# A change to a kernel

A Trainium2 kernel in Tile for eight cores. Each change is traced through the code before it is run; then its result is given, and at the end why.

## The inputs

From the reference program:

~~~python
D_MODEL = 1024
BATCH = 1
SEQ = 256
DEPTH = 2
HEAD_DIM = 64
N_Q_HEADS = 16
N_KV_HEADS = 4
GROUP = N_Q_HEADS // N_KV_HEADS
WINDOW = 128
BLOCK = 128
ROT_DIM = HEAD_DIM // 4
ROPE_THETA = 500000.0
Q_WIDTH = N_Q_HEADS * HEAD_DIM
KV_WIDTH = N_KV_HEADS * HEAD_DIM
D_RNN = 1024
RNN_BLOCKS = 16
RNN_BW = D_RNN // RNN_BLOCKS
CONV_WIDTH = 4
LRU_C = 8.0
POOL_WINDOWS = (2, 4, 8, 16)
N_POOL_GROUPS = len(POOL_WINDOWS)
D_POOL = 1024
POOL_GW = D_POOL // N_POOL_GROUPS
N_BRANCHES = 3
D_FF = 4 * D_MODEL
EPS = 1e-6
NEG_INF = -1e30
D_IN = Q_WIDTH + 2 * KV_WIDTH + 2 * D_RNN + D_POOL + N_BRANCHES * D_MODEL
SPLITS = tuple(np.cumsum([Q_WIDTH, KV_WIDTH, KV_WIDTH, D_RNN, D_RNN, D_POOL]).tolist())
kernel_name = "hybrid_swa_rglru_pool_gated_block"
_drawn_inputs = setup_float32
def setup_float32(seed: int = 0) -> dict:
    key = jax.random.key(0)
    ks = jax.random.split(key, 24)
    f32 = jnp.float32
    def nrm(k, shape, fan_in):
        return jax.random.normal(k, shape, f32) * (fan_in ** -0.5)
    def gain(k, shape):
        return 1.0 + 0.05 * jax.random.normal(k, shape, f32)
    L = DEPTH
    a0 = jax.random.uniform(ks[11], (L, D_RNN), f32, 0.9, 0.999)
    return {
        "x": jax.random.normal(ks[0], (BATCH, SEQ, D_MODEL), f32),
        "norm_mix_pre": gain(ks[1], (L, D_MODEL)),
        "norm_mix_post": gain(ks[2], (L, D_MODEL)),
        "w_in": nrm(ks[3], (L, D_MODEL, D_IN), D_MODEL),
        "attn_sinks": 0.5 * jax.random.normal(ks[4], (L, N_Q_HEADS), f32),
        "w_attn_br": nrm(ks[5], (L, Q_WIDTH, D_MODEL), Q_WIDTH),
        "conv_w": nrm(ks[6], (L, CONV_WIDTH, D_RNN), CONV_WIDTH),
        "conv_b": 0.01 * jax.random.normal(ks[7], (L, D_RNN), f32),
        "w_rg_a": nrm(ks[8], (L, RNN_BLOCKS, RNN_BW, RNN_BW), RNN_BW),
        "b_rg_a": 0.01 * jax.random.normal(ks[9], (L, D_RNN), f32),
        "w_rg_i": nrm(ks[10], (L, RNN_BLOCKS, RNN_BW, RNN_BW), RNN_BW),
        "b_rg_i": 0.01 * jax.random.normal(ks[12], (L, D_RNN), f32),
        "lru_lambda": jnp.log(a0) - jnp.log1p(-a0),
        "w_rnn_br": nrm(ks[13], (L, D_RNN, D_MODEL), D_RNN),
        "w_pool_groups": nrm(ks[14], (L, N_POOL_GROUPS, POOL_GW, POOL_GW), POOL_GW),
        "pool_scale": gain(ks[15], (L, D_POOL)),
        "w_pool_br": nrm(ks[16], (L, D_POOL, D_MODEL), D_POOL),
        "w_out": nrm(ks[17], (L, D_MODEL, D_MODEL), D_MODEL),
        "norm_mlp_pre": gain(ks[18], (L, D_MODEL)),
        "norm_mlp_post": gain(ks[19], (L, D_MODEL)),
        "w_mlp_up": nrm(ks[20], (L, D_MODEL, D_FF), D_MODEL),
        "w_mlp_down": nrm(ks[21], (L, D_FF, D_MODEL), D_FF),
    }
def setup_float32(seed=0):
    import zlib
    import numpy as np
    out = dict(_drawn_inputs(seed))
    spreads = {}
    factors = {'attn_sinks': 4.217, 'conv_b': 4.258, 'b_rg_a': 62.322, 'b_rg_i': 39.283}
    for name, (base, spread) in spreads.items():
        noise = np.random.default_rng([zlib.crc32(name.encode()), seed]).standard_normal(out[name].shape)
        drawn = base * np.exp(spread * noise) if base else spread * noise
        out[name] = __import__('jax').numpy.asarray(drawn.astype(out[name].dtype))
    for name, factor in factors.items():
        out[name] = (out[name] * factor).astype(out[name].dtype)
    return out
def setup_inputs():
    return {k: jnp.asarray(v).astype(jnp.bfloat16) for k, v in setup_float32(0).items()}
~~~

## The kernel

This version passes the check below. Parts that the changes do not touch are left out, as marked.

~~~python
import numpy as np
from concourse import mybir, bass
ALL = ("core_a", "core_b", "hbm")
A = mybir.AluOpType
F = mybir.ActivationFunctionType
AX = mybir.AxisListType
BF = mybir.dt.bfloat16
F32 = mybir.dt.float32
I32 = mybir.dt.int32
EPS = 1e-6
def input_shard_spec():
    return {
        "conv_w": (None, None, ALL),
        "conv_b": (None, ALL),
        "w_rg_a": (None, ALL, None, None),
        "b_rg_a": (None, ALL),
        "w_rg_i": (None, ALL, None, None),
        "b_rg_i": (None, ALL),
        "lru_lambda": (None, ALL),
        "w_attn_br": (None, None, ALL),
        "w_rnn_br": (None, None, ALL),
        "w_pool_br": (None, None, ALL),
# ... lines 23 to 29 left out
def _consts():
# ... lines 31 to 38 left out
    cb = np.concatenate([ident, mprev, mprev, mcur, mcur, sel], 1).astype(ml_dtypes.bfloat16)
    bs = (p[:, None] % 16 == p[None, :] % 16).astype(np.float32)
    em = ((p[:, None] < 16) & (p[:, None] == np.arange(16)[None, :])).astype(np.float32)
    inv = 500000.0 ** (-np.arange(0, 16, 2, dtype=np.float32) / np.float32(16))
    ang = np.arange(256, dtype=np.float32)[:, None] * inv[None, :].astype(np.float32)
    cos, sin = np.cos(ang), np.sin(ang)
    rope = np.stack([cos, cos, sin, -sin], 1).reshape(2, 128, 4, 8).transpose(1, 0, 2, 3).reshape(128, 64)
    cf = np.concatenate([ident, bs, em, rope], 1).astype(np.float32)
    bm = np.zeros((4, 128, 3, 128), np.float32)
    t = np.arange(256)
    for g, w in enumerate((2, 4, 8, 16)):
        d = t[None, :] - t[:, None]
        m = ((d >= 0) & (d < w)) / np.minimum(t + 1, w)[None, :] - np.eye(256)
        bm[g, :, 0] = m[:128, :128]
        bm[g, :, 1] = m[:128, 128:]
        bm[g, :, 2] = m[128:, 128:]
    return cb, cf, bm.reshape(512, 384).astype(ml_dtypes.bfloat16)
class LT:
    def __init__(self, S, pool, tag, cap, shape, dtype, name):
        self.S, self.pool, self.tag, self.cap = S, pool, tag, cap
        self.shape, self.dtype, self.name = shape, dtype, name
        self.t = None
        self.left = 0
        self.slot_free = 0.0
        self.acc = []
    def __getitem__(self, i):
        return self.t[i]
    def alloc(self):
        if self.t is None:
            self.t = self.pool.tile(self.shape, self.dtype, name=self.name, tag=self.tag, bufs=self.cap)
class Op:
    __slots__ = ("i", "eng", "cost", "fn", "deps", "succ", "xfer", "paced", "tiles", "new", "start", "end",
                 "ready", "prio", "ndep", "gate", "ins", "boost", "out", "send")
LAT = {("PE", "PE"): 5, ("DVE", "DVE"): 130, ("ACT", "ACT"): 190, ("POOL", "POOL"): 105}
PRE, POST = 420, 340
LPRE, LPOST, QPRE = 750, 1000, 2300
WINDOW, BIAS = 150, 4000
PASSES, SLOP = 8, 200
WARM0, COLD, FILL, FGAP, DUTY = 1500, 6000, 270, 100, 0.62
class Sched:
    def __init__(self):
        self.ops = []
        self.state = {}
        self.n = 0
        self.held = []
        self.bias = 0
    def tile(self, pool, name, shape, dtype, tag=None, cap=1):
        self.n += 1
        return LT(self, pool, tag or name, cap, shape, dtype, f"{name}_{self.n}")
    def op(self, eng, cost, fn, r=(), w=(), xfer=0, paced=False, after=(), boost=0, send=False):
        o = Op()
        o.i, o.eng, o.cost, o.fn, o.xfer, o.paced = len(self.ops), eng, cost, fn, xfer, paced
        o.boost, o.send = boost + self.bias, send
        o.succ, o.gate, o.ins = [], None, None
        o.out = next((k[0] if isinstance(k, tuple) else k for k in w), None)
        deps = set(after)
        tiles = []
        def split(k):
            t, sub = k if isinstance(k, tuple) else (k, None)
            return (t if isinstance(t, LT) else id(t)), sub
        for k in r:
            t, sub = split(k)
            if t not in tiles:
                tiles.append(t)
            st = self.state.setdefault(t, {})
            for s, (wr, rd) in st.items():
                if s is None or sub is None or s == sub:
                    deps.update(wr)
            st.setdefault(sub, ([], []))[1].append(o)
        for k in w:
            t, sub = split(k)
            if t not in tiles:
                tiles.append(t)
            st = self.state.setdefault(t, {})
            for s, (wr, rd) in st.items():
                if s is None or sub is None or s == sub:
                    deps.update(wr)
                    deps.update(rd)
            if sub is None:
                st.clear()
            st[sub] = ([o], [])
        for t in tiles:
            if isinstance(t, LT) and t.tag == "ps":
                deps.update(p for p in t.acc if p.eng != eng)
                t.acc.append(o)
        deps.discard(o)
        o.deps = deps
        for d in deps:
            d.succ.append(o)
        o.tiles = [t for t in tiles if isinstance(t, LT)]
        for t in o.tiles:
            t.left += 1
        self.ops.append(o)
        return o
    def lat(self, a, b):
        if a == b:
            return LAT.get((a, b), 0)
        return 200 if a == "PE" else 110
    def once(self, avoid):
        window = WINDOW
        ops = self.ops
        for o in ops:
            for t in o.tiles:
                t.left, t.slot_free = 0, 0.0
        for o in ops:
            for t in o.tiles:
                t.left += 1
        for t in self.held:
            t.left += 1
        for o in reversed(ops):
            tail = max((s.prio for s in o.succ), default=0)
            own = o.cost
            if o.xfer:
                own = (PRE + POST if o.send else o.cost + LPRE + LPOST) + o.xfer
            o.prio = tail + own + 100
        free, slots, dma = {}, {}, 0.0
        active = {}
        remaining = set(ops)
        for o in ops:
            o.ndep = len(o.deps)
        ready = [o for o in ops if o.ndep == 0]
        order = []
        while remaining:
            best = None
            cand = []
            for o in ready:
                st = free.get(o.eng, 0.0)
                for d in o.deps:
                    st = max(st, d.ready + (self.lat(d.eng, o.eng) if not d.xfer else 0))
                ok = True
                for t in o.tiles:
                    if t.slot_free is not None and t not in active:
                        key = (id(t.pool), t.tag)
                        used = slots.setdefault(key, [])
                        if len(used) < t.cap:
                            continue
                        done = [u for u in used if u.left == 0]
                        if not done:
                            ok = False
                            break
                        st = max(st, min(u.slot_free for u in done) + 60)
                if not ok:
                    continue
                if o.paced:
                    st = max(st, dma - LPRE - 600)
                    moved = True
                    while moved:
                        moved = False
                        f = max(dma, st + o.cost + LPRE)
                        for a, b in avoid:
                            if f < b and f + o.xfer > a:
                                st = max(st + 1, b - o.cost - LPRE)
                                moved = True
                                break
                cand.append((st, o))
            if not cand:
                raise RuntimeError("stuck: " + str([(o.i, o.eng, [t.name for t in o.tiles]) for o in ready][:10]))
            m = min(c[0] for c in cand)
            st, o = max((c for c in cand if c[0] <= m + window), key=lambda c: (c[1].prio + c[1].boost, -c[0], -c[1].i))
            o.start, o.end = st, st + o.cost
            o.ready = o.end
            if o.xfer:
                if o.send:
                    f = max(dma, st + PRE)
                    o.ready = f + o.xfer + POST
                else:
                    f = max(dma, o.end + (QPRE if o.eng == "POOL" else LPRE))
                    o.ready = f + o.xfer + LPOST
                dma = f + o.xfer
            free[o.eng] = o.end
            for t in o.tiles:
                if t not in active:
                    key = (id(t.pool), t.tag)
                    used = slots.setdefault(key, [])
                    if len(used) >= t.cap:
                        done = [u for u in used if u.left == 0]
                        used.remove(min(done, key=lambda u: u.slot_free))
                    used.append(t)
                    active[t] = True
                t.left -= 1
                t.slot_free = max(t.slot_free, o.ready if o.send else o.end)
            ready.remove(o)
            remaining.discard(o)
            for s in o.succ:
                s.ndep -= 1
                if s.ndep == 0:
                    ready.append(s)
            order.append(o)
        self.order = order
        self.span = max(o.ready for o in order)
        return self.span
    def plan(self):
        avoid, best = [], None
        for it in range(PASSES):
            span = self.once(avoid)
            if best is None or span < best[0]:
                best = (span, avoid)
            avoid = sorted((o.start + PRE - SLOP, o.start + PRE + o.xfer) for o in self.ops if o.send)
        self.once(best[1])
        order = self.order
        order.sort(key=lambda o: (o.start, o.i))
        comp = sorted((o for o in order if o.eng in ("PE", "DVE", "ACT")), key=lambda o: o.end)
        ends = [o.end for o in comp]
        from bisect import bisect_right
        for o in order:
            if o.paced and o.start > 9000:
                j = bisect_right(ends, o.start) - 1
                while j >= 0 and comp[j].start >= o.start:
                    j -= 1
                o.gate = comp[j] if j >= 0 else None
    def warm(self, fn):
        pe = sorted((o for o in self.order if o.eng == "PE"), key=lambda o: o.start)
        extra, t = [], WARM0
        hist = []
        for o in pe + [None]:
            lim = o.start if o is not None else t
            if t < WARM0 < lim:
                t = WARM0
            while t >= WARM0:
                c = 440 if t < COLD else FILL
                if t + c + FGAP > lim:
                    break
                recent = sum(b - max(a, t - 3413) for a, b in hist if b > t - 3413)
                if recent > DUTY * 3413:
                    t += 100
                    continue
                f = Op()
                f.i, f.eng, f.cost, f.fn, f.tiles, f.gate, f.ins = -1, "PE", c, fn, [], None, None
                f.start, f.end = t, t + c
                f.out, f.xfer = None, 0
                hist.append((t, t + c))
                extra.append(f)
                t += c
            if o is not None:
                hist.append((o.start, o.end))
                t = max(t, o.end)
        self.order = sorted(self.order + extra, key=lambda o: (o.start, o.i))
        self.nfill = len(extra)
    def emit(self, gate):
        for o in self.order:
            for t in o.tiles:
                t.alloc()
            o.ins = o.fn()
            if o.gate is not None:
                gate(o.ins, o.gate.ins)
def kernel(tc, ins, outs):
    nc = tc.nc
    PE, DVE, ACT, POOL, SP = nc.tensor, nc.vector, nc.scalar, nc.gpsimd, nc.sync
    G = [list(range(8))]
# ... lines 288 to 294 left out
    def gate(dma, on):
        tc.add_manual_dep(dma.ins, on.ins.name,
                          mybir.DependencyInfo(mybir.DependencyClass.Sync, mybir.DependencyReason.DATA),
                          reason="paced load")
    from contextlib import ExitStack
    with ExitStack() as es:
# ... lines 301 to 304 left out
        S = Sched()
        op = S.op
        def ct(name, shape, dt, tag=None):
            return S.tile(cpool, name, shape, dt, tag=tag)
        def wt(name, shape, dt, cap=2):
            return S.tile(work, name, shape, dt, cap=cap)
        def pt_(name, shape=(128, 512), dt=F32):
            return S.tile(psum, name, list(shape), dt, tag="ps", cap=8)
        U, RSB, OB, HB, PB, RR1, RR2, UM, FIN = {}, {}, {}, {}, {}, {}, {}, {}, {}
        shared = []
        for l in range(2):
            for h in range(2):
                for nm, d in (("u", U), ("um", UM), ("ob", OB), ("hb", HB), ("pb", PB), ("ra", RR1), ("rb", RR2)):
                    if nm == "u" and l == 0:
                        continue
                    d[l, h] = rpool.tile([128, 8, 128], BF, name=f"{nm}{l}{h}")
                    shared.append(d[l, h][:])
        for h in range(2):
            RSB[1, h] = rpool.tile([128, 8, 16], F32, name=f"rsb1{h}")
            shared.append(RSB[1, h][:])
            FIN[h] = rpool.tile([128, 8, 128], BF, name=f"fin{h}")
            shared.append(FIN[h][:])
        NSEM = len(shared)
        cc = es.enter_context(tc.collective(replica_groups=G, shared_outs=shared, sems=NSEM))
        semi = iter(cc.sems)
        def send(dst, src, xfer=728, **kw):
            def f():
                s = next(semi)
                inc = cc.remote_dma_broadcast_einops(dst[:], src[:], remote_sem=s, **kw)
                cc.wait_inc(s, inc, acquire=[dst[:]])
            op("POOL", 100, f, r=[src], w=[dst], xfer=xfer, send=True)
        def ag(dst, src, xfer=728):
            send(dst, src, xfer, repeat="R p f -> S p R f")
        def a2a(dst, src):
            send(dst, src, rearrange="R (S t) (e f) -> S (e t) R f", sizes=dict(S=8, e=8))
        pid = [None]
        def P():
            if pid[0] is None:
                pid[0] = SP.partition_id()
            return pid[0]
        def PQ():
            P()
            if len(pid) == 1:
                pid.append(pid[0] // 2)
            return pid[1]
        def load2(t, sub, dst, src, xfer, cost, paced, boost=0):
            n = 2 if paced else 1
            for i in range(n):
                k = slice(8 // n * i, 8 // n * (i + 1))
                load((t, (sub, i)), lambda k=k: dst()[:, k, :], lambda k=k: src()[:, k, :], xfer / n, cost=cost, paced=paced, boost=boost)
        def load(key, dst, src, xfer, eng="SP", cost=420, paced=False, after=(), boost=0):
            e = {"SP": SP, "ACT": ACT, "POOL": POOL}[eng]
            return op(eng, cost, lambda: e.dma_start(out=dst(), in_=src()), w=[key], xfer=xfer, paced=paced, after=after, boost=boost)
        BIG = 1000000
        W = {}
        w_in = ins["w_in"]
        def cols(l, c0, n, k0=0, k1=8):
            return w_in[l].rearrange("(k p) c -> p k c", p=128)[:, k0:k1, bass.ds(c0, n)]
        ident_t = ct("identb", [128, 128], BF)
        load(ident_t, lambda: ident_t[:], lambda: id_d[:, :], 100, "ACT", boost=BIG)
        rows0 = ct("rows0", [16, 128], BF)
        load(rows0, lambda: rows0[:], lambda: ins["norm_mix_pre"][:, :].rearrange("l (e f) -> (l e) f", f=128), 23, "ACT", boost=BIG - 1)
        lamr = ct("lamr", [2, 128], BF)
        load(lamr, lambda: lamr[:], lambda: ins["lru_lambda"][:, :], 5, "ACT", boost=BIG - 2)
        ropet = ct("ropet", [128, 64], F32)
        load(ropet, lambda: ropet[:], lambda: rope_d[:, :], 182, "ACT", boost=BIG - 3)
        X = {}
        for h in range(2):
            X[h] = wt("tokrow", [128, 1024], BF)
            load(X[h], lambda h=h: X[h][:], lambda h=h: ins["x"][0, 128 * h:128 * h + 128, :], 790, boost=BIG - 12.5 * h)
        def load_in1(l, paced):
            t = W["qkv", l] = ct(f"wqkv{l}", [128, 8, 256], BF, tag="wqkv")
            b = BIG - 10 if l == 0 else 0
            load2(t, None, lambda: t[:, :, 0:128], lambda: cols(l, P() * 128, 128), 1456, 1500 if l == 0 else 600, paced, b)
            load((t, 1), lambda: t[:, :, 128:192], lambda: cols(l, PQ() * 64 + 1024, 64), 728, cost=600, paced=paced, boost=b - 1)
            load((t, 2), lambda: t[:, :, 192:256], lambda: cols(l, PQ() * 64 + 1280, 64), 728, cost=600, paced=paced, boost=b - 2)
            t2 = W["xr", l] = ct(f"wxr{l}", [128, 8, 128], BF, tag="wxr")
            load2(t2, None, lambda: t2[:], lambda: cols(l, P() * 128 + 1536, 128), 1456, 600, paced, b - 3)
        def load_in2(l, paced):
            b = BIG - 20 if l == 0 else 0
            t2 = W["pp", l] = ct(f"wpp{l}", [128, 8, 256], BF, tag="wpp")
            for i in range(2):
                load((t2, i), lambda i=i: t2[:, 4 * i:4 * i + 4, :], lambda i=i: cols(l, PQ() * 256 + 3584, 256, 4 * i, 4 * i + 4), 780, cost=600, paced=paced, boost=b)
            t = W["yr", l] = ct(f"wyr{l}", [128, 8, 128], BF, tag="wyr")
            load2(t, None, lambda: t[:], lambda: cols(l, P() * 128 + 2560, 128), 1456, 600, paced, b - 1)
        def load_in3(l, paced):
            bb = BIG - 30 if l == 0 else 0
            t = W["g", l] = ct(f"wg{l}", [128, 8, 384], BF, tag="wg")
            for b in range(3):
                load2(t, b, lambda b=b: t[:, :, 128 * b:128 * b + 128], lambda b=b: cols(l, P() * 128 + 4608 + 1024 * b, 128), 1456, 600, paced, bb - b)
        def load_br(l, paced):
            for nm in ("w_pool_br", "w_attn_br", "w_rnn_br"):
                t = W[nm, l] = ct(f"{nm}{l}", [128, 8, 128], BF)
                load2(t, None, lambda t=t: t[:], lambda nm=nm: ins[nm][l].rearrange("(k p) c -> p k c", p=128), 1456, 420, paced)
            t3 = W["out", l] = ct(f"wout{l}", [128, 1024], BF)
            load(t3, lambda: t3[:], lambda: ins["w_out"][l], 770, cost=420, paced=paced)
        def load_ud(l, paced):
            t = W["up", l] = ct(f"wup{l}", [128, 8, 512], BF)
            src = ins["w_mlp_up"][l].rearrange("(k p) c -> p k c", p=128)
            for i in range(4):
                load((t, i), lambda i=i: t[:, 2 * i:2 * i + 2, :], lambda i=i: src[:, 2 * i:2 * i + 2, :], 790, paced=paced)
            t2 = W["down", l] = ct(f"wdn{l}", [128, 4, 1024], BF)
            src2 = ins["w_mlp_down"][l].rearrange("(k p) c -> p k c", p=128)
            for i in range(4):
                load((t2, i), lambda i=i: t2[:, i, :], lambda i=i: src2[:, i, :], 790, paced=paced)
        load_in1(0, False)
        bst = ct("bst", [128, 144], BF)
        load(bst, lambda: bst[:], lambda: bs_d[:, :], 190, boost=BIG - 23)
        cft = ct("cft", [128, 272], F32)
        op("DVE", 130, lambda: DVE.tensor_copy(cft[:, 0:128], ident_t[:]), r=[ident_t], w=[(cft, 0)])
        op("DVE", 130, lambda: DVE.tensor_copy(cft[:, 128:272], bst[:]), r=[bst], w=[(cft, 1)])
        cbt = ct("cbt", [128, 384], BF)
        load(cbt, lambda: cbt[:], lambda: cb_d[:, :], 300, boost=BIG - 15)
        rows1 = ct("rows1", [14, 128], BF)
        load((rows1, 0), lambda: rows1[0:8, :], lambda: ins["conv_w"][:, :, :].rearrange("l t c -> (l t) c"), 11, boost=BIG - 12.2)
        for i, nm in enumerate(("conv_b", "b_rg_a", "b_rg_i")):
            load((rows1, 1 + i), lambda i=i: rows1[8 + 2 * i:10 + 2 * i, :], lambda nm=nm: ins[nm][:, :], 3, boost=BIG - 12.3)
        rows2 = ct("rows2", [18, 128], BF)
        load((rows2, 0), lambda: rows2[16:18, :], lambda: ins["pool_scale"][:, :], 3, "POOL", 520, boost=BIG)
        load((rows2, 1), lambda: rows2[0:16, :], lambda: ins["norm_mlp_pre"][:, :].rearrange("l (e f) -> (l e) f", f=128), 23, "POOL", 520)
        rgl = {}
        for i, nm in enumerate(("w_rg_a", "w_rg_i")):
            rgl[i] = ct(f"rgl{i}", [128, 2, 64], BF)
            load(rgl[i], lambda i=i: rgl[i][:], lambda nm=nm: ins[nm][:, :, :, :].rearrange("l b i j -> (b i) l j"), 92, boost=BIG - 17)
        load_in2(0, False)
        bmt = ct("bmt", [128, 3, 128], BF)
        load(bmt, lambda: bmt[:], lambda: bm_d[bass.ds(PQ() * 128, 128), :].rearrange("p (b t) -> p b t", b=3), 273, cost=600, boost=BIG - 21)
        for l in range(2):
            t = W["pg", l] = ct(f"wpg{l}", [128, 2, 128], BF)
            load(t, lambda t=t: t[:], lambda l=l: ins["w_pool_groups"][l, 0].rearrange("(k p) c -> p k c", p=128), 364, boost=BIG - 22 - 10000 * l)
        snk = ct("snk", [1, 4], BF)
        load(snk, lambda: snk[:], lambda: ins["attn_sinks"][:, :].rearrange("l s -> (l s)").unsqueeze(0), 1, "POOL", 520, boost=BIG - 2)
        load_in3(0, False)
        gpost = ct("gpost", [8, 4, 128], BF)
        for i, nm in enumerate(("norm_mix_post", "norm_mlp_post")):
            load((gpost, i), lambda i=i: gpost[:, 2 * i:2 * i + 2, :], lambda nm=nm: ins[nm][:, :].rearrange("l (e f) -> e l f", f=128), 23, "POOL", 520)
        x32 = ct("x32", [32, 1024], BF)
        for h in range(2):
            load((x32, h), lambda h=h: x32[16 * h:16 * h + 16, :], lambda h=h: ins["x"][0, bass.ds(P() * 16 + 128 * h, 16), :], 95, cost=600, boost=BIG - 40)
        load_br(0, True)
        load_ud(0, True)
        ident = lambda: ident_t[:]
        maskpc = lambda b: cbt[:, 128 * b:128 * b + 128].unsqueeze(1).to_broadcast([128, 2, 128])
        identf, bs, em = (lambda: cft[:, 0:128]), (lambda: cft[:, 128:256]), (lambda: cft[:, 256:272])
        rope = lambda h, c: ropet[:].rearrange("p (h c f) -> p h c f", h=2, c=4)[:, h, c:c + 2, :].unsqueeze(1).to_broadcast([128, 3, 2, 8])
        def const(name, shape, val, dt=F32, e="DVE"):
            t = ct(name, shape, dt)
            op(e, 541 if name == "fill" else 130, lambda: (DVE if e == "DVE" else POOL).memset(t[:], val), w=[t])
            return t
        onesf = const("onesf", [128, 128], 1.0)
        ones1 = const("ones1", [1, 128], 1.0, BF)
        fill = const("fill", [128, 512], 0.5, BF)
        fps = pt_("fps")
        op("PE", 263, lambda: PE.matmul(fps[:], lhsT=fill[:, 0:128], rhs=fill[:], start=True, stop=True), r=[fill], w=[fps])
        mhalf = const("mhalf", [128, 1], -0.5)
        epsr = const("epsr", [1, 1], EPS * 1024)
        QKB = {}
        for h in range(2):
            QKB[h] = ct(f"qkb{h}", [128, 6, 64], BF)
            op("DVE", 70, lambda h=h: DVE.memset(QKB[h][:, 3:5, :], 0.0), w=[(QKB[h], "z")])
        XR = {}
        for l in range(2):
            XR[l] = ct(f"xr{l}", [128, 259], BF)
            op("DVE", 70, lambda l=l: DVE.memset(XR[l][:, 0:3], 0.0), w=[(XR[l], "z")])
        bd = {}
        for i in range(2):
            bd[i] = ct(f"bd{i}", [128, 2, 128], BF)
            op("DVE", 100, lambda i=i: DVE.memset(bd[i][:], 0.0), w=[bd[i]])
            for b in range(2):
                r = slice(64 * b, 64 * b + 64)
                op("DVE", 100, lambda i=i, r=r: DVE.tensor_copy(bd[i][r, :, r], rgl[i][r, :, :]), r=[rgl[i]], w=[(bd[i], b)])
        par0 = ct("par0", [128, 18], F32)
        rp = pt_("rp0", (128, 64), BF)
        rl_ = pt_("rpl", (128, 2), BF)
        op("PE", 60, lambda: PE.transpose(rp[:, 0:16], rows0[:], ident_t[0:16, 0:16]), r=[rows0, ident_t], w=[(rp, 0)])
        op("DVE", 70, lambda: DVE.tensor_copy(par0[:, 0:16], rp[:, 0:16]), r=[(rp, 0)], w=[(par0, 0)], boost=2 * BIG)
        op("PE", 60, lambda: PE.transpose(rl_[:], lamr[:], ident_t[0:2, 0:2]), r=[lamr, ident_t], w=[rl_])
        lam = ct("lam", [128, 2], F32)
        op("DVE", 70, lambda: DVE.tensor_copy(lam[:], rl_[:]), r=[rl_], w=[lam])
        par1, par2 = ct("par1", [128, 14], F32), ct("par2", [128, 18], F32)
        rp1, rp2 = pt_("rp1", (128, 14), BF), pt_("rp2", (128, 18), BF)
        op("PE", 60, lambda: PE.transpose(rp1[:], rows1[:], ident_t[0:14, 0:14]), r=[rows1, ident_t], w=[rp1])
        op("DVE", 70, lambda: DVE.tensor_copy(par1[:], rp1[:]), r=[rp1], w=[par1])
        op("PE", 60, lambda: PE.transpose(rp2[:], rows2[:], ident_t[0:18, 0:18]), r=[rows2, ident_t], w=[rp2])
        op("DVE", 70, lambda: DVE.tensor_copy(par2[:], rp2[:]), r=[rp2], w=[par2])
        def small(name, eng, fn, r, cost=70, boost=0):
            t = ct(name, [128, 2], F32)
            op(eng, cost, lambda: fn(t[:]), r=r, w=[t], boost=boost)
            return t
        ax = small("ax", "DVE", lambda o: DVE.scalar_tensor_tensor(o, lam[:], -1.0, lam[:], A.mult, A.max), [lam], boost=BIG)
        ex = small("ex", "ACT", lambda o: ACT.activation(o, ax[:], F.Exp, scale=-1.0), [ax], 1380, BIG)
        u1 = small("u1", "DVE", lambda o: DVE.tensor_scalar(o, ex[:], 1.0, None, A.add), [ex], boost=BIG)
        lnu = small("lnu", "ACT", lambda o: ACT.activation(o, u1[:], F.Ln), [u1], 1380, BIG)
        lnop = S.ops[-1]
        small("lne", "ACT", lambda o: ACT.activation(o, lnu[:], F.Exp), [lnu], 1380, BIG)
        lnop = S.ops[-1]
        cor = small("cor", "DVE", lambda o: DVE.scalar_tensor_tensor(o, u1[:], -1.0, ex[:], A.add, A.subtract), [u1, ex])
        ru = small("ru", "DVE", lambda o: DVE.reciprocal(o, u1[:]), [u1], 80)
        cor2 = small("cor2", "DVE", lambda o: DVE.tensor_tensor(o, cor[:], ru[:], A.mult), [cor, ru])
        l2 = small("l2", "DVE", lambda o: DVE.tensor_tensor(o, lnu[:], cor2[:], A.subtract), [lnu, cor2])
        ls = small("ls", "DVE", lambda o: DVE.scalar_tensor_tensor(o, lam[:], 0.0, l2[:], A.min, A.subtract), [lam, l2])
        c4 = small("c4", "DVE", lambda o: DVE.tensor_scalar(o, ls[:], 4.0, None, A.mult), [ls])
        c8 = small("c8", "DVE", lambda o: DVE.tensor_scalar(o, ls[:], 8.0, None, A.mult), [ls])
        hba = ct("hba", [128, 4], F32)
        op("DVE", 70, lambda: DVE.tensor_scalar(hba[:], par1[:, 10:14], 0.5, None, A.mult), r=[par1], w=[hba])
# ... lines 510 to 513 left out
                op("DVE", 130, lambda l=l, tap=tap: DVE.tensor_scalar(cdiag[l][:, tap, :], ident(), par1[:, 4 * l + tap:4 * l + tap + 1], None, A.mult),
                   r=[ident_t, par1], w=[(cdiag[l], tap)])
# ... lines 516 to 518 left out
        op("DVE", 70, lambda: DVE.tensor_copy(sink[:], sk[:]), r=[sk], w=[sink])
        op("DVE", 70, lambda: DVE.tensor_scalar(nsink[:], sk[:], -1.0, None, A.mult), r=[sk], w=[nsink])
# ... lines 521 to 526 left out
        RC = {}
        for h in range(2):
            u = U[0, h] = ct(f"u0{h}", [128, 8, 128], BF)
            ssx, vx, rx = (wt(n, [128, 1], F32) for n in ("ssx", "vx", "rx"))
            op("ACT", 1040, lambda h=h, ssx=ssx: ACT.activation(junk[:], X[h][:], F.Square, accum_out=ssx[:]), r=[X[h]], w=[ssx, junk], boost=3 * BIG)
            op("DVE", 70, lambda ssx=ssx, vx=vx: DVE.tensor_scalar(vx[:], ssx[:], 1.0 / 1024, EPS, A.mult, A.add), r=[ssx], w=[vx])
            op("POOL", 505, lambda vx=vx, rx=rx: POOL.tensor_tensor(rx[:], vx[:], mhalf[:], A.pow), r=[vx, mhalf], w=[rx], boost=BIG)
            xn = wt("xn", [128, 1024], BF, cap=1)
            op("DVE", 400, lambda h=h, rx=rx, xn=xn: DVE.tensor_scalar(xn[:], X[h][:], rx[:], None, A.mult), r=[X[h], rx], w=[xn])
            for q in range(2):
                xps = pt_("xps", (128, 4, 128), BF)
                def f(q=q, xn=xn, xps=xps):
                    for e in range(4):
                        m = PE.transpose(xps[:, e, :], xn[:, 512 * q + 128 * e:512 * q + 128 * e + 128], ident())
                    return m
                op("PE", 264, f, r=[xn, ident_t], w=[xps])
                if h and q:
                    def f(u=u, xps=xps):
                        for e in range(4):
                            m = ACT.activation(u[:, 4 + e, :], xps[:, e, :], F.Copy, scale=par0[:, 4 + e:5 + e])
                        return m
                    op("ACT", 800, f, r=[xps, (par0, 0)], w=[(u, q)], after=[lnop])
                else:
                    op("DVE", 602, lambda q=q, u=u, xps=xps: DVE.tensor_tensor(u[:, 4 * q:4 * q + 4, :], xps[:],
                       par0[:, 4 * q:4 * q + 4].unsqueeze(2).to_broadcast([128, 4, 128]), A.mult), r=[xps, (par0, 0)], w=[(u, q)])
        def gT(l, kind):
            return (par0[:, 8 * l:8 * l + 8] if kind == 0 else par2[:, 8 * l:8 * l + 8]).unsqueeze(2).to_broadcast([128, 8, 16])
        HO = {}
        xo = pt_("xo", (128, 8, 32), BF)
        def f():
            for e in range(8):
                m = PE.transpose(xo[:, e, :], x32[:, 128 * e:128 * e + 128], ident_t[0:32, 0:32])
            return m
# ... lines 560 to 567 left out
        KT, V, PPT, SC, TG, Y = {}, {}, {}, {}, {}, {}
        def mm8(ps, sl, lhs, rhs, n=8):
            for k in range(n):
                m = PE.matmul(ps[sl], lhsT=lhs(k), rhs=rhs(k), start=k == 0, stop=k == n - 1)
            return m
# ... lines 573 to 582 left out
                op("PE", 60, lambda: PE.matmul(rcp[:], lhsT=rsb()[0:1, :], rhs=onesf[0:1, 0:1], start=True, stop=True), r=rbk + [onesf], w=[rcp])
                op("DVE", 70, lambda: DVE.tensor_copy(rc[:], rcp[:]), r=[rcp], w=[rc])
            rck = [] if rc is None else [rc]
            rcs = lambda: 1.0 if rc is None else rc[:]
            def scaled(out_, ps_, cost, w_):
                if rsb is None:
                    op("DVE", cost, lambda: DVE.tensor_copy(out_(), ps_[:]), r=[ps_], w=w_)
                else:
                    op("DVE", cost, lambda: DVE.tensor_tensor(out_(), ps_[:], rsb(), A.mult), r=[ps_] + rbk, w=w_)
# ... lines 592 to 600 left out
                op("DVE", 120 if rc is None else 179, lambda i=i, t=t: DVE.scalar_tensor_tensor(t[:], x12(), rcs(), rope(h, 2 * i), A.mult, A.mult), r=[ps, ropet] + rck, w=[t])
            op("ACT", 175 if rc is None else 264, lambda: ACT.activation(qkb[:, 0:3, 16:64], q3()[:, :, 16:64], F.Copy, scale=rcs()), r=[ps] + rck, w=[(qkb, "n")])
            op("ACT", 110 if rc is None else 200, lambda: ACT.activation(v[:], ps[:, 192:256], F.Copy, scale=rcs()), r=[ps] + rck, w=[v])
            op("DVE", 95, lambda: DVE.tensor_tensor(qkb[:, 0:3, 0:8], ra[:, :, 0, :], rb[:, :, 1, :], A.add), r=[ra, rb], w=[(qkb, "a")])
            op("DVE", 95, lambda: DVE.tensor_tensor(qkb[:, 0:3, 8:16], ra[:, :, 1, :], rb[:, :, 0, :], A.add), r=[ra, rb], w=[(qkb, "b")])
            op("DVE", 85, lambda: DVE.tensor_copy(qkb[:, 5, :], qkb[:, 2, :]), r=[(qkb, "n"), (qkb, "a"), (qkb, "b")], w=[(qkb, "d")])
            tp = pt_("tp", (128, 384), BF)
            def f():
                for i in range(3):
                    m = PE.transpose(tp[:, 128 * i:128 * i + 128], qkb[:, 2 * i:2 * i + 2, :].rearrange("p a d -> p (a d)"), ident())
                return m
            op("PE", 198, f, r=[qkb, ident_t], w=[tp])
            qkT = KT[l, h] = wt("qkT", [128, 384], BF, cap=4)
            op("DVE", 265, lambda: DVE.tensor_copy(qkT[:], tp[:]), r=[tp], w=[qkT])
# ... lines 615 to 637 left out
                op("DVE", 469, lambda: DVE.tensor_tensor(gz[:], ps5[:], rsb().unsqueeze(1).to_broadcast([128, 3, 128]), A.mult), r=[ps5] + rbk, w=[gz])
                op("ACT", 413, lambda: ACT.activation(tg[:], gz[:], F.Tanh, scale=0.5), r=[gz], w=[tg])
        def attn(l, h):
# ... lines 641 to 644 left out
            def f():
                for b in range(b0, 2):
                    PE.matmul(sc[:, b], lhsT=ident(), rhs=maskpc(b), start=True, stop=False)
                    m = PE.matmul(sc[:, b], lhsT=qT[:, 0:128], rhs=KT[l, h if b else 0][:, 128:384], start=False, stop=True)
                return m
            op("PE", 262 * (2 - b0), f, r=[ident_t, cbt, qT, KT[l, 0]], w=[sc])
            nm, nmx = wt("nm", [128, 2], F32), wt("nmx", [128, 2], F32)
            op("DVE", 598 if h else 331, lambda: DVE.tensor_reduce(nm[:], sc[:, b0:2].rearrange("p b j k -> p j b k"), AX.XY, A.max, negate=True), r=[sc], w=[nm])
            op("DVE", 71, lambda: DVE.scalar_tensor_tensor(nmx[:], nm[:], 0.125, nsink[:, 2 * l:2 * l + 2], A.mult, A.min), r=[nm, nsink], w=[nmx])
# ... lines 654 to 658 left out
            op("DVE", 71, lambda: DVE.tensor_tensor(es_[:], nmx[:], sink[:, 2 * l:2 * l + 2], A.add), r=[nmx, sink], w=[es_])
            op("ACT", 95, lambda: ACT.activation(es2[:], es_[:], F.Exp), r=[es_], w=[es2])
            op("DVE", 71, lambda: DVE.tensor_tensor(dn[:], sm[:], es2[:], A.add), r=[sm, es2], w=[dn])
            op("DVE", 81, lambda: DVE.reciprocal(rd[:], dn[:]), r=[dn], w=[rd])
            bc = pt_("bc", (128, 128))
            def f():
                for j in range(2):
                    m = PE.matmul(bc[64 * j:64 * j + 64, :], lhsT=rd[:, j:j + 1].to_broadcast([128, 64]), rhs=identf(), start=True, stop=True)
                return m
# ... lines 668 to 672 left out
            for j in range(2):
                pTp = pt_("pTp", (128, 2, 128), BF)
                def f(j=j, pTp=pTp):
                    for b in range(b0, 2):
                        m = PE.transpose(pTp[:, b, :], p[:, j, 128 * b:128 * b + 128], ident())
                    return m
                op("PE", 66 * (2 - b0), f, r=[(p, j), ident_t], w=[pTp])
                op("DVE", 260 if h else 200, lambda j=j, pTp=pTp: DVE.tensor_copy(pT[:, j, b0:2, :], pTp[:, b0:2, :]), r=[pTp], w=[(pT, j)])
                def f(j=j):
                    r = slice(64 * j, 64 * j + 64)
                    if h:
                        PE.matmul(o[r, :], lhsT=V[l, 0][:], rhs=pT[:, j, 0, :], start=True, stop=False)
                    return PE.matmul(o[r, :], lhsT=V[l, h][:], rhs=pT[:, j, 1, :], start=not h, stop=True)
                op("PE", 66 * (2 - b0), f, r=[(pT, j), V[l, h], V[l, 0]], w=[(o, j)])
            ob = wt("ob", [128, 128], BF)
            op("DVE", 202, lambda: DVE.tensor_tensor(ob[:], o[:], bcs[:], A.mult), r=[o, bcs], w=[ob])
            ag(OB[l, h], ob)
        def rnn(l, h):
# ... lines 691 to 705 left out
            yi = wt("yi", [128, 128], I32)
            op("DVE", 135, lambda: DVE.tensor_scalar(xq[:], a2[:], 1.0, 0.0, A.subtract, A.min), r=[a2], w=[xq])
            op("DVE", 135, lambda: DVE.tensor_scalar(yi[:], xq[:].bitcast(I32), -0.5, float(0x1F3759DF), A.mult, A.add), r=[xq], w=[yi])
            y = lambda: yi[:].bitcast(F32)
            op("DVE", 202, lambda: DVE.tensor_tensor(xy[:], xq[:], y(), A.mult), r=[xq, yi], w=[xy])
            op("DVE", 202, lambda: DVE.tensor_tensor(s[:], xy[:], y(), A.mult), r=[xy, yi], w=[s])
            op("DVE", 202, lambda: DVE.scalar_tensor_tensor(q[:], s[:], 10.0 / 3.0, s[:], A.add, A.mult), r=[s], w=[q])
            op("DVE", 202, lambda: DVE.scalar_tensor_tensor(bt[:], q[:], 5.0, xy[:], A.add, A.mult), r=[q, xy], w=[bt])
            op("DVE", 202, lambda: DVE.scalar_tensor_tensor(ix[:], ti[:], 1.0, xc[:], A.add, A.mult), r=[ti, xc], w=[ix])
            op("DVE", 202, lambda: DVE.tensor_tensor(uu[:], bt[:], ix[:], A.mult), r=[bt, ix], w=[uu])
            hs = wt("hs", [128, 128], F32, cap=3)
            prev = SC.get(l)
            op("DVE", 316, lambda: DVE.tensor_tensor_scan(hs[:], a[:], uu[:], prev[:, 127:128] if prev is not None else 0.0, A.mult, A.add),
               r=[a, uu] + ([prev] if prev is not None else []), w=[hs])
            SC[l] = hs
            yv = Y[l, h]
            y2, w1, w2, th, gl = (wt(n, [128, 128], F32) for n in ("y2", "w1", "w2", "th", "gl"))
            op("ACT", 200, lambda: ACT.activation(y2[:], yv[:], F.Square), r=[yv], w=[y2])
            op("POOL", 257, lambda: POOL.tensor_scalar(w1[:], y2[:], 0.044715, 1.0, A.mult, A.add), r=[y2], w=[w1])
            op("POOL", 411, lambda: POOL.tensor_tensor(w2[:], w1[:], yv[:], A.mult), r=[w1, yv], w=[w2])
            op("ACT", 200, lambda: ACT.activation(th[:], w2[:], F.Tanh, scale=0.7978845608028654), r=[w2], w=[th])
            op("DVE", 202, lambda: DVE.scalar_tensor_tensor(gl[:], th[:], 1.0, yv[:], A.add, A.mult), r=[th, yv], w=[gl])
            ro = wt("ro", [128, 128], BF)
            op("DVE", 202, lambda: DVE.scalar_tensor_tensor(ro[:], gl[:], -0.5 * 3.0 / 16.0, hs[:], A.mult, A.mult), r=[gl, hs], w=[ro])
            ag(HB[l, h], ro)
        def poolbr(l, h):
            ps = pt_("plp", (128, 256))
            def f():
                for i in range(2):
                    o = ps[:, 128 * i:128 * i + 128]
                    c = slice(128 * i, 128 * i + 128)
                    if h:
                        PE.matmul(o, lhsT=PPT[l, 0][:, c], rhs=bmt[:, 1, :], start=True, stop=False)
                    m = PE.matmul(o, lhsT=PPT[l, h][:, c], rhs=bmt[:, 2 * h, :], start=not h, stop=True)
                return m
# ... lines 741 to 749 left out
        def merge(l, h):
            tg = TG[l, h]
            parts = []
            for b, (nm, d) in ((2, ("w_pool_br", PB)), (0, ("w_attn_br", OB)), (1, ("w_rnn_br", HB))):
                ps = pt_("br", (128, 128))
                w = W[nm, l]
                op("PE", 530, lambda ps=ps, w=w, d=d: mm8(ps, (slice(None),), lambda k: w[:, k, :], lambda k: d[l, h][:, k, :]), r=[w, d[l, h]], w=[ps])
                g = wt(f"gb{b}", [128, 128], F32)
                op("DVE", 202, lambda g=g, ps=ps, b=b: DVE.scalar_tensor_tensor(g[:], tg[:, b, :], 1.0, ps[:], A.add, A.mult), r=[tg, ps], w=[g])
                parts.append(g)
            s = wt("ms", [128, 128], F32)
            op("DVE", 202, lambda: DVE.tensor_tensor(s[:], parts[0][:], parts[1][:], A.add), r=parts[0:2], w=[s])
            mg = wt("mg", [128, 128], BF)
            op("DVE", 202, lambda: DVE.tensor_tensor(mg[:], s[:], parts[2][:], A.add), r=[s, parts[2]], w=[mg])
            mx = wt("tokrow", [128, 1024], BF)
            wo = W["out", l]
            for n in range(2):
                ps = pt_("wops")
                c = slice(512 * n, 512 * n + 512)
                op("PE", 263, lambda ps=ps, c=c: PE.matmul(ps[:], lhsT=mg[:], rhs=wo[:, c], start=True, stop=True), r=[mg, wo], w=[ps])
                if n:
                    op("ACT", 478, lambda ps=ps, c=c: ACT.activation(mx[:, c], ps[:], F.Copy, scale=0.5), r=[ps], w=[(mx, n)])
                else:
                    op("DVE", 598, lambda ps=ps, c=c: DVE.tensor_scalar(mx[:, c], ps[:], 0.5, None, A.mult), r=[ps], w=[(mx, n)])
            a2a(RR1[l, h], mx)
        def reduce_norm(l, h, rr, gv, gtile, r2=None, final=False):
            ps = pt_("rsp", (128, 128))
            op("PE", 530, lambda: mm8(ps, (slice(None),), lambda k: ident(), lambda k: rr[:, k, :]), r=[ident_t, rr], w=[ps])
            ssq = wt("ssq", [128, 1], F32)
            op("ACT", 290, lambda: ACT.activation(junk[:, 128 * h:128 * h + 128], ps[:], F.Square, accum_out=ssq[:], **({} if r2 is None else {"scale": r2[:]})),
               r=[ps] + ([r2] if r2 is not None else []), w=[ssq, (junk, h)])
            b_ps = pt_("bps", (128, 1))
            op("PE", 60, lambda: PE.matmul(b_ps[:], lhsT=bs(), rhs=ssq[:], start=True, stop=True), r=[(cft, 1), ssq], w=[b_ps])
            v = wt("v1", [128, 1], F32)
            op("DVE", 70, lambda: DVE.tensor_scalar(v[:], b_ps[:], EPS * 1024, None, A.add), r=[b_ps], w=[v])
            r = wt("r1", [128, 1], F32)
            op("POOL", 505, lambda: POOL.tensor_tensor(r[:], v[:], mhalf[:], A.pow), r=[v, mhalf], w=[r])
            t = wt("nrm", [128, 128], F32)
            op("DVE", 202, lambda: DVE.tensor_tensor(t[:], ps[:], gtile(), A.mult), r=[ps, gv], w=[t])
            hn = wt("hbf", [128, 128], BF) if final else wt("hn", [128, 128], F32, cap=4)
            ho = HO[h]
            op("DVE", 202, lambda: DVE.scalar_tensor_tensor(hn[:], t[:], r[:], ho[:], A.mult, A.add), r=[t, r, ho], w=[hn])
            HO[h] = hn
            return hn
        def stats(hn, h):
            ssq = wt("ssq2", [128, 1], F32)
            op("ACT", 290, lambda: ACT.activation(junk[:, 256 + 128 * h:384 + 128 * h], hn[:], F.Square, accum_out=ssq[:]), r=[hn], w=[ssq, (junk, 2 + h)])
            b_ps = pt_("bps2", (128, 1))
            op("PE", 60, lambda: PE.matmul(b_ps[:], lhsT=bs(), rhs=ssq[:], start=True, stop=True), r=[(cft, 1), ssq], w=[b_ps])
            v = wt("v2", [128, 1], F32)
            op("DVE", 70, lambda: DVE.tensor_scalar(v[:], b_ps[:], 1.0 / 1024, EPS, A.mult, A.add), r=[b_ps], w=[v])
            return v
        def sendT(hn, kind, l, dst):
            tp = pt_("hT", (128, 128))
            op("PE", 220, lambda: PE.transpose(tp[:], hn[:], identf()), r=[hn, (cft, 0)], w=[tp])
            uo = wt("uo", [128, 16, 8], BF)
            op("DVE", 202, lambda: DVE.tensor_tensor(uo[:].rearrange("p t e -> p e t"), tp[:].rearrange("p (e t) -> p e t", e=8), gT(l, kind), A.mult),
               r=[tp, (par0, 0), par2], w=[uo])
            S_ = dst
            def f():
                s = next(semi)
                inc = cc.remote_dma_broadcast_einops(S_[:], uo[:].rearrange("p t e -> p (t e)"), remote_sem=s, repeat="R p f -> S p R f")
                cc.wait_inc(s, inc, acquire=[S_[:]])
            op("POOL", 100, f, r=[uo], w=[S_], xfer=728, send=True)
        R2, GP2 = {}, {}
        def post_mix(l, h):
            hn = reduce_norm(l, h, RR1[l, h], gpo, lambda: gpo[:, l, :])
            sendT(hn, 1, l, UM[l, h])
            v = stats(hn, h)
            r2 = R2[l, h] = wt("r2", [128, 1], F32)
            op("DVE", 75, lambda: DVE.reciprocal(r2[:], v[:]), r=[v], w=[r2])
            g2 = GP2[l, h] = wt("gp2", [128, 128], F32)
            op("DVE", 135, lambda: DVE.tensor_scalar(g2[:], gpo[:, 2 + l, :], r2[:], None, A.mult), r=[gpo, r2], w=[g2])
# ... lines 823 to 835 left out
                op("DVE", 202, lambda c=c: DVE.tensor_tensor(ff[:, c], rl[:, c], rl[:, c], A.mult), r=[(rl, n)], w=[(ff, n)])
# ... lines 837 to 840 left out
                    def f(half=half, n=n):
                        for j in (2 * half, 2 * half + 1):
                            m = PE.matmul(dn[n][:], lhsT=ff[:, 128 * j:128 * j + 128], rhs=wd[:, j, 512 * n:512 * n + 512], start=j == 0, stop=j == 3)
                        return m
                    op("PE", 530, f, r=[(ff, half), (wd, 2 * half), (wd, 2 * half + 1)], w=[dn[n]])
            op("DVE", 598, lambda: DVE.tensor_copy(ysb[:, 0:512], dn[0][:]), r=[dn[0]], w=[(ysb, 0)])
            op("ACT", 478, lambda: ACT.copy(ysb[:, 512:1024], dn[1][:]), r=[dn[1]], w=[(ysb, 1)])
            a2a(RR2[l, h], ysb)
        def post_mlp(l, h):
            g2 = GP2[l, h]
            hn = reduce_norm(l, h, RR2[l, h], g2, lambda: g2[:], R2[l, h], l == 1)
            if l == 0:
                sendT(hn, 0, 1, U[1, h])
                v = stats(hn, h)
                r = wt("r3", [128, 1], F32)
                op("POOL", 505, lambda: POOL.tensor_tensor(r[:], v[:], mhalf[:], A.pow), r=[v, mhalf], w=[r])
                d = wt("dd", [128, 16], F32)
                op("DVE", 75, lambda: DVE.tensor_scalar(d[:], em(), r[:], None, A.mult), r=[(cft, 1), r], w=[d])
                ps = pt_("rsb2", (128, 16))
                op("PE", 60, lambda: PE.matmul(ps[:], lhsT=onesf[:], rhs=d[:], start=True, stop=True), r=[onesf, d], w=[ps])
                ro = wt("rso", [128, 16], F32)
                op("DVE", 80, lambda: DVE.tensor_copy(ro[:], ps[:]), r=[ps], w=[ro])
                ag(RSB[1, h], ro, 182)
            else:
                send(FIN[h], hn, repeat="R (e t) f -> S (R t) e f", sizes=dict(e=8))
                op("SP", 420, lambda: SP.dma_start(out=out[0, 128 * h:128 * h + 128, :], in_=FIN[h][:].rearrange("p e f -> p (e f)")), r=[FIN[h]], xfer=728)
        for l in range(2):
            if l == 1:
# ... lines 869 to 879 left out
            for h in range(2):
# ... lines 881 to 884 left out
                post_mlp(l, h)
        S.held.append(fps)
        S.plan()
        S.warm(lambda: PE.matmul(fps[:], lhsT=fill[:, 0:128], rhs=fill[:], start=True, stop=True))
# ... lines 889 to 891 left out
~~~

## The check

Each version is built for the chip and then run in the instruction-level simulator with its race detector on. The run must end, and the outputs must be finite and agree with the reference within bounds. A version can fail by a data race, a semaphore race, a deadlock, NaN or inf, wrong values, a read of memory that it has not written, or a refusal by the build. The simulator fills memory that was never written with NaN and refuses most reads of bytes that still belong to an earlier tile. Tile gives a tile its slot at its first write; tiles of one tag take their slots in the order in which the code first writes them, while other ready work may be reordered; a deadlock over slots is found when the kernel is built.

## Change 1, to the kernel above

~~~diff
--- before.py
+++ after.py
@@ -457,7 +457,7 @@
         fps = pt_("fps")
         op("PE", 263, lambda: PE.matmul(fps[:], lhsT=fill[:, 0:128], rhs=fill[:], start=True, stop=True), r=[fill], w=[fps])
         mhalf = const("mhalf", [128, 1], -0.5)
-        epsr = const("epsr", [1, 1], EPS * 1024)
+        epsr = const("epsr", [128, 1], EPS * 8)
         QKB = {}
         for h in range(2):
             QKB[h] = ct(f"qkb{h}", [128, 6, 64], BF)
@@ -779,11 +779,12 @@
             op("ACT", 290, lambda: ACT.activation(junk[:, 128 * h:128 * h + 128], ps[:], F.Square, accum_out=ssq[:], **({} if r2 is None else {"scale": r2[:]})),
                r=[ps] + ([r2] if r2 is not None else []), w=[ssq, (junk, h)])
             b_ps = pt_("bps", (128, 1))
-            op("PE", 60, lambda: PE.matmul(b_ps[:], lhsT=bs(), rhs=ssq[:], start=True, stop=True), r=[(cft, 1), ssq], w=[b_ps])
-            v = wt("v1", [128, 1], F32)
-            op("DVE", 70, lambda: DVE.tensor_scalar(v[:], b_ps[:], EPS * 1024, None, A.add), r=[b_ps], w=[v])
+            def f():
+                PE.matmul(b_ps[:], lhsT=bs(), rhs=ssq[:], start=True, stop=False)
+                return PE.matmul(b_ps[:], lhsT=onesf[:], rhs=epsr[:], start=False, stop=True)
+            op("PE", 60, f, r=[(cft, 1), ssq, onesf, epsr], w=[b_ps])
             r = wt("r1", [128, 1], F32)
-            op("POOL", 505, lambda: POOL.tensor_tensor(r[:], v[:], mhalf[:], A.pow), r=[v, mhalf], w=[r])
+            op("POOL", 505, lambda: POOL.tensor_tensor(r[:], b_ps[:], mhalf[:], A.pow), r=[b_ps, mhalf], w=[r])
             t = wt("nrm", [128, 128], F32)
             op("DVE", 202, lambda: DVE.tensor_tensor(t[:], ps[:], gtile(), A.mult), r=[ps, gv], w=[t])
             hn = wt("hbf", [128, 128], BF) if final else wt("hn", [128, 128], F32, cap=4)
~~~

### Trace

1. The diff, hunk by hunk.
 - Hunk 1: `epsr` changes from a `[1, 1]` F32 tile holding `EPS * 1024` to `[128, 1]` holding `EPS * 8`; pool `cpool`, tag `epsr`, DVE memset.
 - Hunk 2a: in `reduce_norm`, the single matmul into `b_ps` (`[128, 1]` F32, tag `ps`) becomes two, `start=True, stop=False` then `start=False, stop=True`; the second takes `lhsT=onesf[:]` and `rhs=epsr[:]`.
 - Hunk 2b: the tile `v1` and its DVE add are removed.
 - Hunk 2c: the POOL `pow` now reads `b_ps[:]` in place of `v[:]`, and the dependency list names `b_ps`.

2. Value of the added term. `onesf` is `[128, 128]` of 1.0 and `epsr` is `[128, 1]` of 8e-6. Each output partition receives the sum over 128 partitions, 128 × 8e-6 = 1.024e-3. The removed line added `EPS * 1024` = 1.024e-3. The numbers agree.

3. Is `epsr` written before its read? `const("epsr", ...)` issues `DVE.memset(t[:], val)` over the whole tile with `w=[t]`, and the new op lists `epsr` in `r`. `onesf` is likewise written by `const`. Both writes precede the first `reduce_norm` in program order, and the scheduler receives the edges. A memset of `[128, 1]` F32 takes 4 bytes per partition, as the `[1, 1]` tile did, since fewer partitions still reserve the bytes on all. No space question arises.

4. Does any other printed reader of `epsr` depend on the `[1, 1]` shape or on the value `EPS * 1024`? The printed lines show no other use; `proj` is partly left out, where an rms over rows could read it. The printed part of `proj` uses `rsb()[0:1, :]` with `onesf[0:1, 0:1]` and no `epsr`. The unseen lines cannot be settled and carry no weight here.

5. Accumulation in PSUM. The first matmul has `start=True`, clearing the bits over the bank's written quadrants and overwriting column 0 on 128 partitions. The second, with `start=False`, finds the bits set and adds. Could a warm filler come between with its own `start=True`? Both matmuls sit in one `f`, and `emit` calls `o.fn()` whole. Fillers write `fps`, a different tile with a slot of its own held by `S.held`; two live tiles of tag `ps` do not share a bank. The group stays intact. Operand types are F32 on both sides in both matmuls, so no mixing occurs.

6. Can the chip perform the read by POOL? The new line is `POOL.tensor_tensor(r[:], b_ps[:], mhalf[:], A.pow)`, where `b_ps = pt_("bps", (128, 1))` and `pt_` allocates with `S.tile(psum, ...)`. The first input is therefore a PSUM operand of an instruction named explicitly on `nc.gpsimd`, with no `nc.any` to route it elsewhere. The Trainium skill's page "PSUM — Partial Sum Buffer" states that GpSimd can neither read nor write PSUM and that a GpSimd instruction with a PSUM operand fails the back end's verifier.

7. Did the previous code cross this boundary anywhere? Earlier, `v` was an SBUF tile from `wt("v1", ...)`, written by DVE from `b_ps`, and POOL read `v`. The same shape survives in `stats`, where DVE writes `v2` from `b_ps` and POOL reads `v` in `post_mlp`. The other printed POOL computations, `rx` from `vx`, `w1` from `y2` and `w2` from `w1` and `yv`, name `wt` tiles on their own printed allocations except `yv`, whose allocation lies in the omitted part of `proj`. So the removed `v1` step was the evacuation from PSUM to SBUF, and its deletion leaves POOL on an unreachable memory.

8. Is the changed line reached? `reduce_norm` is called from `post_mix` unconditionally and from `post_mlp` for each `l` and `h`; the printed loop reaches `post_mlp(l, h)` for two layers and two halves, so at least four instances are emitted. The lambda runs in `S.emit`, while the kernel is being built. No branch avoids it.

9. Remaining ordering. The `tag == "ps"` rule in `op` adds edges from PE to POOL through `t.acc`, so the planner emits the matmuls before the POOL read of the bank. `S.lat("PE", "POOL")` returns 200, a planning number only. Removing `v1` frees a tag and strands no reader, since `r` alone feeds `hn`. No race or slot cycle follows from these lines.

10. Weighing. The epsilon arithmetic, the accumulation group and the ordering close. The operand of step 6 does not: a GpSimd instruction reading PSUM is emitted on every schedule, and it is an operand the hardware rules do not allow. It should be met at build, before any simulated value matters. The forecast is a refusal by the build.

Verdict before the run: the build refuses it (chance of passing: 3 in 100).

### Result

The version was refused by the build.

~~~text
ValueError: I-877 (InstTensorTensor): ins[0], tensor 'bps_216_870', is in PSUM, which the Pool engine (nc.gpsimd) cannot read or write, and the compiler refuses it. Issue this instruction on nc.vector or nc.scalar, or give it a tensor in SBUF
~~~

## Why change 1 failed

Another version passed the same check. Against the failing version:

~~~diff
--- before.py
+++ after.py
@@ -68,12 +68,12 @@
             self.t = self.pool.tile(self.shape, self.dtype, name=self.name, tag=self.tag, bufs=self.cap)
 class Op:
     __slots__ = ("i", "eng", "cost", "fn", "deps", "succ", "xfer", "paced", "tiles", "new", "start", "end",
-                 "ready", "prio", "ndep", "gate", "ins", "boost", "out", "send")
+                 "ready", "prio", "ndep", "gate", "ins", "boost", "out", "send", "need")
 LAT = {("PE", "PE"): 5, ("DVE", "DVE"): 130, ("ACT", "ACT"): 190, ("POOL", "POOL"): 105}
 PRE, POST = 420, 340
 LPRE, LPOST, QPRE = 750, 1000, 2300
 WINDOW, BIAS = 150, 4000
-PASSES, SLOP = 8, 200
+PASSES, SLOP, LEAD, URGENT = 8, 300, 20000, 1000
 WARM0, COLD, FILL, FGAP, DUTY = 1500, 6000, 270, 100, 0.62
 class Sched:
     def __init__(self):
@@ -89,7 +89,7 @@
         o = Op()
         o.i, o.eng, o.cost, o.fn, o.xfer, o.paced = len(self.ops), eng, cost, fn, xfer, paced
         o.boost, o.send = boost + self.bias, send
-        o.succ, o.gate, o.ins = [], None, None
+        o.succ, o.gate, o.ins, o.need = [], None, None, 0.0
         o.out = next((k[0] if isinstance(k, tuple) else k for k in w), None)
         deps = set(after)
         tiles = []
@@ -180,11 +180,13 @@
                 if not ok:
                     continue
                 if o.paced:
-                    st = max(st, dma - LPRE - 600)
+                    st = max(st, dma - LPRE - 600, min(o.need - LEAD, 1e8))
                     moved = True
                     while moved:
                         moved = False
                         f = max(dma, st + o.cost + LPRE)
+                        if f + o.xfer + LPOST + URGENT > o.need:
+                            break
                         for a, b in avoid:
                             if f < b and f + o.xfer > a:
                                 st = max(st + 1, b - o.cost - LPRE)
@@ -228,12 +230,21 @@
         self.span = max(o.ready for o in order)
         return self.span
     def plan(self):
-        avoid, best = [], None
+        avoid, best, need = [], None, {}
+        self.spans = []
         for it in range(PASSES):
             span = self.once(avoid)
+            self.spans.append(round(span))
             if best is None or span < best[0]:
-                best = (span, avoid)
+                best = (span, avoid, need)
+            need = {}
+            for o in self.ops:
+                if o.paced:
+                    need[o] = min(s.start for s in o.succ)
+                    o.need = need[o]
             avoid = sorted((o.start + PRE - SLOP, o.start + PRE + o.xfer) for o in self.ops if o.send)
+        for o in self.ops:
+            o.need = best[2].get(o, 0.0)
         self.once(best[1])
         order = self.order
         order.sort(key=lambda o: (o.start, o.i))
@@ -457,7 +468,7 @@
         fps = pt_("fps")
         op("PE", 263, lambda: PE.matmul(fps[:], lhsT=fill[:, 0:128], rhs=fill[:], start=True, stop=True), r=[fill], w=[fps])
         mhalf = const("mhalf", [128, 1], -0.5)
-        epsr = const("epsr", [128, 1], EPS * 8)
+        epsr = const("epsr", [1, 1], EPS * 1024)
         QKB = {}
         for h in range(2):
             QKB[h] = ct(f"qkb{h}", [128, 6, 64], BF)
@@ -779,12 +790,11 @@
             op("ACT", 290, lambda: ACT.activation(junk[:, 128 * h:128 * h + 128], ps[:], F.Square, accum_out=ssq[:], **({} if r2 is None else {"scale": r2[:]})),
                r=[ps] + ([r2] if r2 is not None else []), w=[ssq, (junk, h)])
             b_ps = pt_("bps", (128, 1))
-            def f():
-                PE.matmul(b_ps[:], lhsT=bs(), rhs=ssq[:], start=True, stop=False)
-                return PE.matmul(b_ps[:], lhsT=onesf[:], rhs=epsr[:], start=False, stop=True)
-            op("PE", 60, f, r=[(cft, 1), ssq, onesf, epsr], w=[b_ps])
+            op("PE", 60, lambda: PE.matmul(b_ps[:], lhsT=bs(), rhs=ssq[:], start=True, stop=True), r=[(cft, 1), ssq], w=[b_ps])
+            v = wt("v1", [128, 1], F32)
+            op("DVE", 70, lambda: DVE.tensor_scalar(v[:], b_ps[:], EPS * 1024, None, A.add), r=[b_ps], w=[v])
             r = wt("r1", [128, 1], F32)
-            op("POOL", 505, lambda: POOL.tensor_tensor(r[:], b_ps[:], mhalf[:], A.pow), r=[b_ps, mhalf], w=[r])
+            op("POOL", 505, lambda: POOL.tensor_tensor(r[:], v[:], mhalf[:], A.pow), r=[v, mhalf], w=[r])
             t = wt("nrm", [128, 128], F32)
             op("DVE", 202, lambda: DVE.tensor_tensor(t[:], ps[:], gtile(), A.mult), r=[ps, gv], w=[t])
             hn = wt("hbf", [128, 128], BF) if final else wt("hn", [128, 128], F32, cap=4)
~~~

The message names `ins[0]` of an `InstTensorTensor`, tensor `bps_216_870`, as a PSUM operand of the Pool engine. That is the tile from `b_ps = pt_("bps", (128, 1))`, and `pt_` allocates with `S.tile(psum, ...)`. In the printed code only `reduce_norm` uses the name `bps`; `stats` uses `bps2`. The change deleted `v = wt("v1", [128, 1], F32)` and the DVE `tensor_scalar` that read `b_ps` into it, then gave the bank straight to Pool: `POOL.tensor_tensor(r[:], b_ps[:], mhalf[:], A.pow)`. When `emit` called that lambda, the instruction was built with `b_ps` as its first input and refused.

The deciding rule, in the message and in the Trainium skill's PSUM page, is that GpSimd can neither read nor write PSUM. The epsilon arithmetic plays no part: 128 × 8e-6 equals `EPS * 1024`, 1.024e-3.

The repair restores `v`, written by DVE from `b_ps`, and makes Pool read `v[:]`, an SBUF tile. This removes the illegal operand itself and so cures the fault. The restored `epsr` line goes with the undone matmul pair and is not needed to lift this refusal. The other hunks (`need`, `LEAD`, `URGENT`, `SLOP`, `spans`) alter only the planner's timing and order of ops; they change no operand, so they neither cause nor lift it.

On a chip. The build refuses this version, so no program exists and nothing reaches a chip.

The trace in hindsight. Step 6 decided it: it followed `b_ps` to `pt_`, saw the explicit `nc.gpsimd` issue and applied the PSUM rule; step 7 identified the lost `v1` evacuation and step 8 showed that the line is reached. Two are loose in wording. Step 7 says that the other Pool computations name `wt` tiles except `yv`, yet `rx` also reads `mhalf`, which `const` makes with `ct`. Step 9 says that `r` alone feeds `hn`, yet `hn` also reads `t` and `ho`; what holds is that `v` had no printed reader but the `pow` that writes `r`. Recounted, 128 × 8e-6 = 1.024e-3 holds, and the printed loop over `post_mlp` alone gives four calls of `reduce_norm`. The result confirms the operand finding only; the accumulation pair of step 5 and the ordering of step 9 were not run. Step 4 rested partly on left-out lines, which it assigns to a function `proj` whose name is not printed, and step 7 left the allocation of `yv` open; neither carried the forecast.

To carry over. When a change removes an intermediate copy or folds its arithmetic into a matmul, check which engine reads the matmul's output next: a Pool instruction cannot take the PSUM tile that the removed DVE step used to bring into SBUF.
